# A change to a kernel

A Trainium2 kernel in Tile. Each change is traced through the code before it is run; then its result is given, and at the end why.

## The inputs

From the reference program:

~~~python
D_MODEL = 2048
BATCH = 1
SEQ = 256
DEPTH = 1
PLE_DIM = 256
N_HEADS = 16
HEAD_DIM = 128
D_ATTN = N_HEADS * HEAD_DIM
D_RNN = ((4 * D_MODEL // 3 + 255) // 256) * 256
N_RNN_BLOCKS = 16
RNN_BLOCK = D_RNN // N_RNN_BLOCKS
CONV_WIDTH = 4
LRU_C = 8.0
D_FF = ((8 * D_MODEL + 3 * 256 - 1) // (3 * 256)) * 256
Q_BLOCK = 128
EPS = 1e-6
IN_WIDTHS = (D_RNN, D_RNN, D_ATTN, D_ATTN, D_ATTN, D_MODEL, D_MODEL)
D_IN = sum(IN_WIDTHS)
IN_SPLIT_POINTS = tuple(int(v) for v in np.cumsum(IN_WIDTHS)[:-1])
kernel_name = "hybrid_rglru_stickbreaking_block"
_drawn_inputs = setup_inputs
def setup_inputs(seed: int = 0) -> dict:
    key = jax.random.key(seed)
    ks = jax.random.split(key, 24)
    f32 = jnp.float32
    def nrm(k, shape, fan_in):
        return jax.random.normal(k, shape, f32) * (fan_in ** -0.5)
    def gain(k, shape):
        return 1.0 + 0.02 * jax.random.normal(k, shape, f32)
    u = jax.random.uniform(ks[9], (DEPTH, D_RNN), f32, 0.9, 0.999)
    s = u ** (1.0 / LRU_C)
    lru_lambda = jnp.log(s) - jnp.log1p(-s)
    return {
        "x": jax.random.normal(ks[0], (BATCH, SEQ, D_MODEL), f32),
        "p": jax.random.normal(ks[1], (DEPTH, BATCH, SEQ, PLE_DIM), f32),
        "g_mix": gain(ks[2], (DEPTH, D_MODEL)),
        "w_in": nrm(ks[3], (DEPTH, D_MODEL, D_IN), D_MODEL),
        "conv_w": nrm(ks[4], (DEPTH, CONV_WIDTH, D_RNN), CONV_WIDTH),
        "conv_b": 0.02 * jax.random.normal(ks[5], (DEPTH, D_RNN), f32),
        "w_rg_a": nrm(ks[6], (DEPTH, N_RNN_BLOCKS, RNN_BLOCK, RNN_BLOCK), RNN_BLOCK),
        "b_rg_a": 0.02 * jax.random.normal(ks[7], (DEPTH, D_RNN), f32),
        "w_rg_x": nrm(ks[8], (DEPTH, N_RNN_BLOCKS, RNN_BLOCK, RNN_BLOCK), RNN_BLOCK),
        "b_rg_x": 0.02 * jax.random.normal(ks[10], (DEPTH, D_RNN), f32),
        "lru_lambda": lru_lambda,
        "q_gain": gain(ks[11], (DEPTH, HEAD_DIM)),
        "k_gain": gain(ks[12], (DEPTH, HEAD_DIM)),
        "w_rnn_out": nrm(ks[13], (DEPTH, D_RNN, D_MODEL), D_RNN),
        "w_attn_out": nrm(ks[14], (DEPTH, D_ATTN, D_MODEL), D_ATTN),
        "w_o": nrm(ks[15], (DEPTH, D_MODEL, D_MODEL), D_MODEL),
        "g_ffn": gain(ks[16], (DEPTH, D_MODEL)),
        "w_ffn_gu": nrm(ks[17], (DEPTH, D_MODEL, 2 * D_FF), D_MODEL),
        "w_ffn_down": nrm(ks[18], (DEPTH, D_FF, D_MODEL), D_FF),
        "g_ple": gain(ks[19], (DEPTH, D_MODEL)),
        "w_ple_gate": nrm(ks[20], (DEPTH, D_MODEL, D_MODEL), D_MODEL),
        "w_ple_proj": nrm(ks[21], (DEPTH, PLE_DIM, D_MODEL), PLE_DIM),
    }
def setup_inputs(seed=0):
    import zlib
    import numpy as np
    out = dict(_drawn_inputs(seed))
    spreads = {}
    factors = {'g_mix': 5.507,
     'b_rg_a': 8.0,
     'b_rg_x': 8.0,
     'q_gain': 8.0,
     'k_gain': 8.0,
     'g_ffn': 4.468,
     'g_ple': 64.0,
     'conv_b': 2.697}
    for name, (base, spread) in spreads.items():
        noise = np.random.default_rng([zlib.crc32(name.encode()), seed]).standard_normal(out[name].shape)
        drawn = base * np.exp(spread * noise) if base else spread * noise
        out[name] = __import__('jax').numpy.asarray(drawn.astype(out[name].dtype))
    for name, factor in factors.items():
        out[name] = (out[name] * factor).astype(out[name].dtype)
    return out
~~~

## The kernel

This version passes the check below.

~~~python
import math
from contextlib import ExitStack
import concourse.bass as bass
import concourse.tile as tile
from concourse import mybir
from concourse._compat import with_exitstack
F32 = mybir.dt.float32
F32R = mybir.dt.float32r
AF = mybir.ActivationFunctionType
ALU = mybir.AluOpType
P = 128
S = 256
D = 2048
DR = 2816
DA = 2048
DFF = 5632
PLE = 256
NB = 16
RB = DR // NB
HD = 128
EPS = 1e-6
KD = D // P
KR = DR // P
NPR = KR // 2
NPD = KD // 2
NHP = 8
FQ = [12, 10, 12, 10]
FQ0 = [0, 12, 22, 34]
NEG = -1e30
C_XR, C_GR, C_Q, C_K, C_V, C_GTR, C_GTA = 0, 22, 44, 60, 76, 92, 108
PC_CW, PC_CB, PC_BA, PC_BX, PC_LAM = 0, 88, 110, 132, 154
PC_GM, PC_GF, PC_GP, PC_QG, PC_KG = 176, 192, 208, 224, 225
NPC = 226
def rg_k_tiles(j):
    b0 = (P * j) // RB
    b1 = (P * j + P - 1) // RB
    k0 = (RB * b0) // P
    k1 = (RB * (b1 + 1) - 1) // P
    return list(range(k0, k1 + 1))
GATE_R_AT = {1: 0, 3: 1, 5: 2, 7: 3, 8: 4, 9: 5}
def plan():
    out = []
    def proj(c0, p):
        for e in range(2):
            m = c0 + 2 * p + e
            out.append((("in", m), [("in", k, m) for k in range(KD)]))
    def gates(p):
        t = []
        for w in ("rga", "rgx"):
            for e in range(2):
                t += [(w, k, 2 * p + e) for k in rg_k_tiles(2 * p + e)]
        if len(t) <= 16:
            out.append((("rg", p), t))
        else:
            h = len(t) // 2
            out.append((("rg", p), t[:h]))
            out.append((("rg2", p), t[h:]))
    def dense(w, m, ks, tag=0):
        out.append(((w, m, tag), [(w, k, m) for k in ks]))
    proj(C_XR, 0)
    for p in range(NPR):
        if p + 1 < NPR:
            proj(C_XR, p + 1)
        proj(C_GR, p)
        gates(p)
        if p in GATE_R_AT:
            proj(C_GTR, GATE_R_AT[p])
    for g in range(len(GATE_R_AT), NPD):
        proj(C_GTR, g)
    for m in range(KD):
        dense("ro", m, range(KR))
    for hp in range(NHP):
        proj(C_Q, hp)
        proj(C_K, hp)
        for h in range(2):
            out.append((("v", hp, h), [("in", k, C_V + 2 * hp + e)
                                       for k in range(8 * h, 8 * h + 8) for e in range(2)]))
    for p in range(4):
        proj(C_GTA, p)
    for p in range(NPD):
        dense("ao", 2 * p, range(KD))
        dense("ao", 2 * p + 1, range(KD))
        if p + 4 < NPD:
            proj(C_GTA, p + 4)
    for m in range(KD):
        dense("wo", m, range(KD))
    def gu(q):
        for f in range(FQ0[q], FQ0[q] + FQ[q], 2):
            for m in (f, f + 1, 44 + f, 45 + f):
                dense("gu", m, range(KD))
    def down(q):
        for m in range(KD):
            dense("dn", m, range(FQ0[q], FQ0[q] + FQ[q]), q)
    gu(0)
    gu(1)
    down(0)
    gu(2)
    down(1)
    gu(3)
    down(2)
    down(3)
    for p in range(NPD):
        if p % 4 == 0:
            out.append((("pp", p), [("pp", k, m) for m in range(2 * p, 2 * p + 8)
                                    for k in range(2)]))
        dense("pg", 2 * p, range(KD))
        dense("pg", 2 * p + 1, range(KD))
    return out
PLAN = plan()
def cuts_of(i, nt):
    if i == 0:
        return [0, 2, 8, nt]
    n = -(-nt // 8)
    return [round(nt * j / n) for j in range(n + 1)]
CHUNKS = []
OFFS = []
LAST = []
WTOT = 0
for _i, (_k, _t) in enumerate(PLAN):
    _c = cuts_of(_i, len(_t))
    for _a, _b in zip(_c[:-1], _c[1:]):
        CHUNKS.append((_i, _a, _b))
        OFFS.append(WTOT)
        WTOT += P * P * (_b - _a)
    LAST.append(len(CHUNKS))
class Stream:
    def __init__(self, nc, w, p32, phl, ahead_dma, ahead_split):
        self.nc, self.w = nc, w
        self.p32, self.phl = p32, phl
        self.ad, self.asp = ahead_dma, ahead_split
        self.n_dma = self.n_split = self.pos = 0
        self.raw, self.parts = {}, {}
    def dma_to(self, n):
        n = min(n, len(CHUNKS))
        while self.n_dma < n:
            j = self.n_dma
            i, a, b = CHUNKS[j]
            c = P * (b - a)
            t = self.p32.tile([P, 1024], F32, tag="w32", name=f"w32_{j}")
            src = self.w[OFFS[j]:OFFS[j] + P * c].rearrange("(p c) -> p c", p=P)
            self.nc.sync.dma_start(t[:, :c], src)
            self.raw[j] = t
            self.n_dma += 1
    def split_to(self, n):
        n = min(n, len(CHUNKS))
        self.dma_to(n)
        while self.n_split < n:
            j = self.n_split
            i, a, b = CHUNKS[j]
            t = self.raw.pop(j)
            c = P * (b - a)
            hi = self.phl.tile([P, 1024], F32R, tag="whi", name=f"whi_{j}")
            lo = self.phl.tile([P, 1024], F32R, tag="wlo", name=f"wlo_{j}")
            self.nc.scalar.activation(hi[:, :c], t[:, :c], AF.Copy)
            self.nc.vector.tensor_tensor(lo[:, :c], t[:, :c], hi[:, :c].bitcast(F32), ALU.subtract)
            res = self.parts.setdefault(i, [])
            for x in range(b - a):
                s = slice(x * P, (x + 1) * P)
                res.append((hi[:, s], lo[:, s], hi, lo, x * P))
            self.n_split += 1
    def take(self, key):
        i = self.pos
        assert PLAN[i][0] == key, (PLAN[i][0], key)
        self.pos += 1
        n = LAST[i]
        self.split_to(n)
        self.dma_to(n + self.ad)
        self.split_to(n + self.asp)
        return self.parts.pop(i)
@with_exitstack
def tile_hybrid_block(ctx: ExitStack, tc: tile.TileContext, xT: bass.AP, pT: bass.AP,
                      prm: bass.AP, w: bass.AP, out: bass.AP):
    nc = tc.nc
    cst = ctx.enter_context(tc.tile_pool(name="cst", bufs=1))
    p32 = ctx.enter_context(tc.tile_pool(name="p32", bufs=4))
    phl = ctx.enter_context(tc.tile_pool(name="phl", bufs=4))
    act = ctx.enter_context(tc.tile_pool(name="act", bufs=1))
    pps = ctx.enter_context(tc.tile_pool(name="pps", bufs=8, space=bass.MemoryType.PSUM))
    NT = {"A": (8, 1024), "B": (11, 1024), "C": (8, 512), "X": (4, 1024), "T": (13, 512)}
    cnt = [0]
    def tl(tag, dt=F32):
        cnt[0] += 1
        n, c = NT[tag]
        return act.tile([P, c], dt, tag=tag, name=f"{tag}_{cnt[0]}", bufs=n)
    def psum():
        cnt[0] += 1
        return pps.tile([P, 512], F32, tag="ps", name=f"ps_{cnt[0]}")
    def f32(ap):
        return ap.bitcast(F32)
    def tt(o, a, b, op):
        nc.vector.tensor_tensor(o, a, b, op)
    def stt(o, a, s, b, op0, op1):
        nc.vector.scalar_tensor_tensor(o, a, s, b, op0, op1)
    def actv(o, i, f, **kw):
        nc.scalar.activation(o, i, f, **kw)
    S_ = Stream(nc, w, p32, phl, 4, 2)
    def load_x(t, i):
        nc.sync.dma_start(t, xT[:, 2 * i:2 * i + 2, :].rearrange("p k s -> p (k s)"))
    prm_sb = cst.tile([P, NPC], F32, tag="prm", name="prm_sb")
    nc.scalar.dma_start(prm_sb, prm)
    xt = [tl("C") for _ in range(NPD)]
    load_x(xt[0], 0)
    S_.dma_to(1)
    load_x(xt[1], 1)
    load_x(xt[2], 2)
    S_.dma_to(2)
    for i in range(3, NPD):
        load_x(xt[i], i)
    S_.dma_to(4)
    def pc(base, j):
        return prm_sb[:, base + j:base + j + 1]
    ones = cst.tile([P, P], F32, tag="ones", name="ones")
    nc.vector.memset(ones, 1.0)
    eps_t = cst.tile([P, 1], F32, tag="eps", name="eps_t")
    nc.vector.memset(eps_t, EPS)
    one_t = cst.tile([P, 1], F32, tag="one", name="one_t")
    nc.vector.memset(one_t, 1.0)
    zero_t = cst.tile([P, 1], F32, tag="zero", name="zero_t")
    nc.vector.memset(zero_t, 0.0)
    ones_r = cst.tile([P, P], F32R, tag="onesr", name="ones_r")
    nc.vector.tensor_copy(ones_r, ones)
    tmp = tl("T")
    later_r = cst.tile([P, P], F32R, tag="laterr", name="later_r")
    nc.gpsimd.affine_select(tmp[:, :P], ones, [[-1, P]], ALU.is_gt, 0.0, base=0, channel_multiplier=1)
    nc.vector.tensor_copy(later_r, tmp[:, :P])
    ident_r = cst.tile([P, P], F32R, tag="identr", name="ident_r")
    tmp2 = tmp[:, P:2 * P]
    nc.gpsimd.affine_select(tmp2, ones, [[-1, P]], ALU.is_equal, 0.0, base=0, channel_multiplier=1)
    nc.vector.tensor_copy(ident_r, tmp2)
    zt = tl("T")
    z256 = zt[:, :256]
    nc.vector.memset(z256, 0.0)
    neg = []
    for kt in range(2):
        m = cst.tile([P, 256], F32R, tag=f"neg{kt}", name=f"neg{kt}")
        tm = zt[:, 256:] if kt else tmp[:, 256:]
        nc.gpsimd.affine_select(tm, z256, [[1, 256]], ALU.is_gt, NEG, base=-P * kt,
                                channel_multiplier=-1)
        nc.vector.tensor_copy(m, tm)
        neg.append(m)
    w1t = []
    for n in ("h", "l"):
        t = cst.tile([P, 512], F32R, tag=f"w1{n}", name=f"w1{n}")
        nc.gpsimd.memset(t.bitcast(F32), 0.0)
        w1t.append(t)
    lam = prm_sb[:, PC_LAM:PC_LAM + KR]
    sc = [cst.tile([P, KR], F32, tag=f"sc{i}", name=f"sc{i}") for i in range(6)]
    actv(sc[0], lam, AF.Abs)
    actv(sc[0], sc[0], AF.Exp, scale=-1.0)
    nc.vector.tensor_scalar(sc[1], sc[0], 2.0, None, ALU.add)
    nc.vector.reciprocal(sc[1], sc[1])
    tt(sc[0], sc[0], sc[1], ALU.mult)
    tt(sc[1], sc[0], sc[0], ALU.mult)
    nc.vector.tensor_scalar(sc[2], sc[1], 1.0 / 17.0, None, ALU.mult)
    for d in (15.0, 13.0, 11.0, 9.0, 7.0, 5.0, 3.0):
        stt(sc[2], sc[2], 1.0 / d, sc[1], ALU.add, ALU.mult)
    stt(sc[2], sc[2], 1.0, sc[0], ALU.add, ALU.mult)
    nc.vector.tensor_scalar(sc[3], lam, -1.0, 0.0, ALU.mult, ALU.max)
    stt(sc[3], sc[2], 2.0, sc[3], ALU.mult, ALU.add)
    cA = cst.tile([P, KR], F32, tag="cA", name="cA")
    cT = cst.tile([P, KR], F32, tag="cT", name="cT")
    nc.vector.tensor_scalar(cA, sc[3], -8.0, None, ALU.mult)
    nc.vector.tensor_scalar(cT, sc[3], -4.0, None, ALU.mult)
    qg = cst.tile([P, 1], F32, tag="qg", name="qg")
    nc.vector.tensor_scalar(qg, pc(PC_QG, 0), 1.0 / math.sqrt(HD), None, ALU.mult)
    def rsqrt_mean(o, ps, n):
        actv(o, ps, AF.Ln, scale=1.0 / n, bias=eps_t)
        actv(o, o, AF.Exp, scale=-0.5)
    rstd = [cst.tile([P, 256], F32, tag=f"rstd{i}", name=f"rstd{i}") for i in range(3)]
    def parts(t):
        v = t.rearrange("p (e x s) -> p e x s", e=2, x=2)
        return v[:, :, 0, :], v[:, :, 1, :]
    def pair(t):
        return t.rearrange("p (e s) -> p e s", e=2)
    def split(src, tag):
        t = tl(tag, F32R)
        hi, lo = parts(t)
        actv(hi, pair(src), AF.Copy)
        tt(lo, pair(src), f32(hi), ALU.subtract)
        return t
    def rhs(pairs, k):
        o = (k % 2) * 512
        return pairs[k // 2][:, o:o + 512]
    def mm(ps, wt, x, first, last):
        wide = lambda: nc.tensor.matmul(ps, wt[0], x, start=first, stop=last)
        low = lambda: nc.tensor.matmul(ps[:, :256], wt[1], x[:, :256], start=False, stop=False)
        if first:
            wide()
            low()
        else:
            low()
            wide()
    def mm3(o, wt, xh, xl, start, stop):
        nc.tensor.matmul(o, wt[0], xh, start=start, stop=False)
        nc.tensor.matmul(o, wt[0], xl, start=False, stop=False)
        nc.tensor.matmul(o, wt[1], xh, start=False, stop=stop)
    def evac(o, ps):
        actv(o, ps[:, 256:], AF.Copy)
        tt(o, ps[:, :256], o, ALU.add)
    def dense(keys, xs, n, mid=None):
        res = []
        for e, key in enumerate(keys):
            ps = psum()
            wt = S_.take(key)
            for k in range(n):
                mm(ps, wt[k], rhs(xs, k), k == 0, k == n - 1)
            res.append(ps)
            if e == 0 and mid is not None:
                mid()
        return res
    def dense_sum(keys, xs, n, tag, mid=None):
        t = tl(tag)
        pss = dense(keys, xs, n, mid)
        for e in range(2):
            evac(t[:, e * 256:e * 256 + 256], pss[e])
        return t
    def in_keys(c0, p):
        return [("in", c0 + 2 * p), ("in", c0 + 2 * p + 1)]
    def norm_parts(x1, acc, first, gcol, p, tag, sq=True):
        t = tl(tag, F32R)
        hi, lo = parts(t)
        for e in range(2):
            s = slice(e * 256, e * 256 + 256)
            actv(hi[:, e, :], x1[:, s], AF.Identity, scale=pc(gcol, 2 * p + e))
            stt(lo[:, e, :], x1[:, s], pc(gcol, 2 * p + e), f32(hi[:, e, :]), ALU.mult,
                ALU.subtract)
        if sq:
            norm_sq(x1, acc, first)
        return t
    def norm_sq(x1, acc, first):
        if first:
            actv(acc, x1, AF.Square)
        else:
            q = tl("T")
            actv(q, x1, AF.Square)
            tt(acc, acc, q, ALU.add)
    def norm_end(acc, r):
        pn = psum()
        for e in range(2):
            nc.tensor.matmul(pn[:, :256], ones, acc[:, e * 256:e * 256 + 256], start=(e == 0),
                             stop=(e == 1))
        rsqrt_mean(r, pn[:, :256], D)
    def scaled(t, r):
        for e in range(2):
            s = slice(e * 256, e * 256 + 256)
            tt(t[:, s], t[:, s], r, ALU.mult)
    acc0 = tl("T")
    xg = [norm_parts(xt[i], None, False, PC_GM, i, "B", False) for i in range(NPD)]
    h = []
    def norm_x():
        for i in range(NPD):
            norm_sq(xt[i], acc0, i == 0)
        norm_end(acc0, rstd[0])
    def norm_h():
        for i in range(NPD):
            for e in range(2):
                s = slice(e * 256, e * 256 + 256)
                stt(xt[i][:, s], xt[i][:, s], pc(PC_GM, 2 * i + e), rstd[0], ALU.mult, ALU.mult)
            h.append(split(xt[i], "A"))
    xc, xcs, gel, y, gtr = {}, {}, {}, [], [None] * NPD
    def from_h(c0, p, tag, early=False, mid=None):
        t = dense_sum(in_keys(c0, p), xg if early else h, KD, tag, mid)
        if early:
            scaled(t, rstd[0])
        return t
    def rnn_x(p, early=False, mid=None):
        s_ = from_h(C_XR, p, "T", early, mid)
        t = tl("T")
        for e in range(2):
            j = 2 * p + e
            o = e * 256
            actv(t[:, o:o + 256], s_[:, o:o + 256], AF.Identity, scale=pc(PC_CW, 3 * KR + j),
                 bias=pc(PC_CB, j))
            for d in range(1, 4):
                stt(t[:, o + d:o + 256], s_[:, o:o + 256 - d], pc(PC_CW, (3 - d) * KR + j),
                    t[:, o + d:o + 256], ALU.mult, ALU.add)
        xc[p] = t
        xcs[p] = split(t, "X")
    def rnn_g(p, early=False):
        g = from_h(C_GR, p, "T", early)
        actv(g, g, AF.Gelu_apprx_tanh)
        gel[p] = g
    def rnn_gates(p):
        i = S_.pos
        wts = S_.take(("rg", p))
        if PLAN[i + 1][0] == ("rg2", p):
            wts = wts + S_.take(("rg2", p))
        n = 0
        pss = []
        for _ in range(2):
            ps = psum()
            for e in range(2):
                ks = rg_k_tiles(2 * p + e)
                for x, k in enumerate(ks):
                    t = rhs(xcs, k)
                    mm3(ps[:, e * 256:e * 256 + 256], wts[n], t[:, :256], t[:, 256:], x == 0,
                        x == len(ks) - 1)
                    n += 1
            pss.append(ps)
        r, i_, a = tl("T"), tl("T"), tl("T")
        for e in range(2):
            s = slice(e * 256, e * 256 + 256)
            actv(r[:, s], pss[0][:, s], AF.Sigmoid, bias=pc(PC_BA, 2 * p + e))
        for e in range(2):
            s = slice(e * 256, e * 256 + 256)
            actv(i_[:, s], pss[1][:, s], AF.Sigmoid, bias=pc(PC_BX, 2 * p + e))
        for e in range(2):
            s = slice(e * 256, e * 256 + 256)
            actv(a[:, s], r[:, s], AF.Exp, scale=cA[:, 2 * p + e:2 * p + e + 1])
        for e in range(2):
            s = slice(e * 256, e * 256 + 256)
            actv(r[:, s], r[:, s], AF.Tanh, scale=cT[:, 2 * p + e:2 * p + e + 1])
        nc.vector.tensor_scalar(r, r, -1.0, 1e-30, ALU.mult, ALU.max)
        actv(r, r, AF.Sqrt)
        tt(i_, i_, xc[p], ALU.mult)
        stt(r, a, 1.0, r, ALU.add, ALU.mult)
        tt(i_, i_, r, ALU.mult)
        for e in range(2):
            s = slice(e * 256, e * 256 + 256)
            nc.vector.tensor_tensor_scan(r[:, s], a[:, s], i_[:, s], 0.0, ALU.mult, ALU.add)
        tt(r, r, gel[p], ALU.mult)
        y.append(split(r, "B"))
    def gate_r(g):
        t = from_h(C_GTR, g, "C")
        actv(t, t, AF.Sigmoid)
        gtr[g] = t
    rnn_x(0, True, norm_x)
    for p in range(NPR):
        if p + 1 < NPR:
            rnn_x(p + 1, p == 0, norm_h if p == 0 else None)
        rnn_g(p, p == 0)
        rnn_gates(p)
        if p in GATE_R_AT:
            gate_r(GATE_R_AT[p])
    for g in range(len(GATE_R_AT), NPD):
        gate_r(g)
    for p in range(NPD):
        t = dense_sum([("ro", 2 * p + e, 0) for e in range(2)], y, KR, "T")
        tt(gtr[p], t, gtr[p], ALU.mult)
    mix_r = gtr
    qs, ks, vs, zst, ost = {}, {}, {}, {}, []
    def qk_a(t):
        sq = tl("T")
        actv(sq, t, AF.Square)
        sh, sl = tl("T", F32R), tl("T", F32R)
        actv(sh, sq, AF.Copy)
        tt(sl, sq, f32(sh), ALU.subtract)
        return t, sh, sl
    def qk_b(st, gain):
        t, sh, sl = st
        pn = psum()
        nc.tensor.matmul(pn, ones_r, sh, start=True, stop=False)
        nc.tensor.matmul(pn, ones_r, sl, start=False, stop=True)
        r = tl("T")
        rsqrt_mean(r, pn, HD)
        stt(t, t, gain, r, ALU.mult, ALU.mult)
        return split(t, "X")
    def v_proj(hp, mid):
        pa, pb = psum(), psum()
        for hf in range(2):
            if hf:
                mid()
            wt = S_.take(("v", hp, hf))
            for x in range(8):
                k = 8 * hf + x
                _, _, hi, lo, off = wt[2 * x]
                wh, wl = hi[:, off:off + 256], lo[:, off:off + 256]
                xx = rhs(h, k)
                for t, ps in enumerate((pa, pb)):
                    xh, xl = xx[:, t * P:t * P + P], xx[:, 256 + t * P:256 + t * P + P]
                    o = ps[:, :256]
                    nc.tensor.matmul(o, xh, wh, start=(k == 0), stop=False)
                    nc.tensor.matmul(o, xh, wl, start=False, stop=False)
                    nc.tensor.matmul(o, xl, wh, start=False, stop=(k == KD - 1))
        t = tl("B", F32R)
        hi, lo = parts(t)
        for e, ps in enumerate((pa, pb)):
            actv(hi[:, e, :], ps[:, :256], AF.Copy)
            tt(lo[:, e, :], ps[:, :256], f32(hi[:, e, :]), ALU.subtract)
        vs[hp] = t
    Z3 = [P, 768]
    def z3(dt, tag):
        cnt[0] += 1
        return act.tile(Z3, dt, tag=tag, name=f"{tag}_{cnt[0]}", bufs=1)
    def halves(ps1):
        return ps1.rearrange("p (h q) -> p h q", h=2)[:, :, P:]
    def part1(t):
        return t[:, 512:].rearrange("p (h q) -> p h q", h=2)
    def att_z(hp):
        qt, kt_ = qs.pop(hp), ks.pop(hp)
        pss = []
        for kt in range(2):
            ps = psum()
            for e in range(2):
                o = ps[:, e * 256:e * 256 + 256]
                q_, k_ = rhs([qt], e), rhs([kt_], e)
                c = kt * P
                nc.tensor.matmul(o, ident_r, neg[kt], start=True, stop=False)
                mm3(o, (k_[:, c:c + P], k_[:, 256 + c:256 + c + P]), q_[:, :256], q_[:, 256:],
                    False, True)
            pss.append(ps)
        zz = [(pss[0], lambda t: t[:, :512]), (halves(pss[1]), part1)]
        e_, nk = z3(F32, "ze"), z3(F32, "znk")
        for zp, v in zz:
            actv(v(e_), zp, AF.Abs)
        actv(e_, e_, AF.Exp, scale=-1.0)
        actv(e_, e_, AF.Ln, bias=one_t)
        for zp, v in zz:
            stt(v(nk), zp, 0.0, v(e_), ALU.max, ALU.add)
        nh, nl = z3(F32R, "znh"), z3(F32R, "znl")
        actv(nh, nk, AF.Copy)
        tt(nl, nk, f32(nh), ALU.subtract)
        for zp, v in zz:
            stt(v(e_), zp, 0.0, v(e_), ALU.min, ALU.subtract)
        zst[hp] = (e_, nh, nl)
    def att_e(hp):
        ls, nh, nl = zst.pop(hp)
        p0, p1 = psum(), psum()
        nc.tensor.matmul(p0, later_r, nh[:, :512], start=True, stop=False)
        nc.tensor.matmul(p0, later_r, nl[:, :512], start=False, stop=False)
        o = halves(p0)
        nc.tensor.matmul(o, ones_r, part1(nh), start=False, stop=False)
        nc.tensor.matmul(o, ones_r, part1(nl), start=False, stop=True)
        nc.tensor.matmul(p1[:, :256], later_r, nh[:, 512:], start=True, stop=False)
        nc.tensor.matmul(p1[:, :256], later_r, nl[:, 512:], start=False, stop=True)
        tt(ls[:, :512], ls[:, :512], p0, ALU.subtract)
        tt(ls[:, 512:], ls[:, 512:], p1[:, :256], ALU.subtract)
        actv(ls, ls, AF.Exp)
        wh, wl = tl("T", F32R), tl("T", F32R)
        w1h, w1l = w1t
        actv(wh, ls[:, :512], AF.Copy)
        actv(halves(w1h), part1(ls), AF.Copy)
        tt(wl, ls[:, :512], f32(wh), ALU.subtract)
        tt(halves(w1l), part1(ls), f32(halves(w1h)), ALU.subtract)
        zst[hp] = ((wh, wl), (w1h, w1l))
    def att_o(hp):
        ws = zst.pop(hp)
        vt = vs.pop(hp)
        ps = psum()
        for e in range(2):
            o = ps[:, e * 256:e * 256 + 256]
            s = slice(e * 256, e * 256 + 256)
            for kt in range(2):
                v_ = rhs([vt], kt)
                c = e * P
                mm3(o, (v_[:, c:c + P], v_[:, 256 + c:256 + c + P]), ws[kt][0][:, s],
                    ws[kt][1][:, s], kt == 0, kt == 1)
        ost.append(split(ps, "B"))
    gta = {}
    def gate_a(g, mid=None):
        t = from_h(C_GTA, g, "T", mid=mid)
        actv(t, t, AF.Sigmoid)
        gta[g] = t
    qa, ka = {}, {}
    def norm_q(hp):
        qs[hp] = qk_b(qa.pop(hp), qg)
    def norm_k(hp):
        ks[hp] = qk_b(ka.pop(hp), pc(PC_KG, 0))
    for hp in range(NHP):
        qa[hp] = qk_a(from_h(C_Q, hp, "T", mid=(lambda: att_z(hp - 1)) if hp else None))
        ka[hp] = qk_a(from_h(C_K, hp, "T", mid=lambda: norm_q(hp)))
        if hp:
            att_e(hp - 1)
        v_proj(hp, lambda: norm_k(hp))
        if hp:
            att_o(hp - 1)
    gate_a(0, lambda: att_z(NHP - 1))
    gate_a(1)
    att_e(NHP - 1)
    gate_a(2)
    att_o(NHP - 1)
    gate_a(3)
    mix = []
    for p in range(NPD):
        t = dense_sum([("ao", 2 * p + e, 0) for e in range(2)], ost, KD, "T")
        g = gta.pop(p)
        tt(t, t, g, ALU.mult)
        tt(t, t, mix_r[p], ALU.add)
        if p + 4 < NPD:
            gate_a(p + 4)
        mix.append(split(t, "B" if p < 3 else "A"))
    def add_to(t, pss):
        for e in range(2):
            o = t[:, e * 256:e * 256 + 256]
            tt(o, pss[e][:, 256:], o, ALU.add)
            tt(o, pss[e][:, :256], o, ALU.add)
    x1, hg = [], []
    acc = tl("T")
    for p in range(NPD):
        xr = tl("C")
        load_x(xr, p)
        add_to(xr, dense([("wo", 2 * p + e, 0) for e in range(2)], mix, KD))
        x1.append(xr)
        hg.append(norm_parts(xr, acc, p == 0, PC_GF, p, "B"))
    norm_end(acc, rstd[1])
    acts = {}
    def gu(q):
        res = []
        for i, f in enumerate(range(FQ0[q], FQ0[q] + FQ[q], 2)):
            g = dense_sum([("gu", f + e, 0) for e in range(2)], hg, KD, "T")
            scaled(g, rstd[1])
            actv(g, g, AF.Silu)
            u = dense_sum([("gu", 44 + f + e, 0) for e in range(2)], hg, KD, "T")
            scaled(u, rstd[1])
            tt(u, u, g, ALU.mult)
            res.append(split(u, "A" if q % 2 == 0 or i >= 3 else "B"))
        acts[q] = res
    def down(q, last=None):
        a = acts.pop(q)
        for p in range(NPD):
            add_to(x1[p], dense([("dn", 2 * p + e, q) for e in range(2)], a, FQ[q]))
            if last is not None:
                last(p)
    gu(0)
    gu(1)
    down(0)
    gu(2)
    down(1)
    gu(3)
    down(2)
    hg3 = []
    acc2 = tl("T")
    pt = tl("T")
    nc.sync.dma_start(pt, pT.rearrange("p k s -> p (k s)"))
    pts = [split(pt, "X")]
    down(3, lambda p: hg3.append(norm_parts(x1[p], acc2, p == 0, PC_GP, p, "B")))
    norm_end(acc2, rstd[2])
    ppw = None
    for p in range(NPD):
        if p % 4 == 0:
            ppw = S_.take(("pp", p))
        pp = tl("T")
        for e in range(2):
            ps = psum()
            for k in range(2):
                mm(ps, ppw[4 * (p % 4) + 2 * e + k], rhs(pts, k), k == 0, k == 1)
            evac(pp[:, e * 256:e * 256 + 256], ps)
        for e in range(2):
            s = slice(e * 256, e * 256 + 256)
            ps = dense([("pg", 2 * p + e, 0)], hg3, KD)[0]
            t = tl("T")[:, :256]
            evac(t, ps)
            tt(t, t, rstd[2], ALU.mult)
            actv(t, t, AF.Sigmoid)
            tt(t, t, pp[:, s], ALU.mult)
            tt(t, t, x1[p][:, s], ALU.add)
            nc.sync.dma_start(out[:, 2 * p + e, :], t)
    assert S_.pos == len(PLAN)
def _pack_weights(np, mats):
    blocks = []
    for j, a, e in CHUNKS:
        tiles = PLAN[j][1][a:e]
        b = np.empty((P, len(tiles), P), np.float32)
        for i, (wn, k, m) in enumerate(tiles):
            b[:, i, :] = mats[wn][k * P:(k + 1) * P, m * P:(m + 1) * P]
        blocks.append(b.reshape(-1))
    return np.concatenate(blocks)
def kernel(x, p, g_mix, w_in, conv_w, conv_b, w_rg_a, b_rg_a, w_rg_x, b_rg_x, lru_lambda,
           q_gain, k_gain, w_rnn_out, w_attn_out, w_o, g_ffn, w_ffn_gu, w_ffn_down, g_ple,
           w_ple_gate, w_ple_proj):
    import numpy as np
    import concourse.bacc as _bacc
    import concourse.tile as _tile
    from concourse.bass_utils import run_bass_kernel_spmd as _run
    def arr(a):
        return np.asarray(a)
    def block_diag(wb):
        wb = arr(wb)[0]
        full = np.zeros((DR, DR), np.float32)
        for n in range(NB):
            full[n * RB:(n + 1) * RB, n * RB:(n + 1) * RB] = wb[n]
        return full
    mats = {"in": arr(w_in)[0], "rga": block_diag(w_rg_a), "rgx": block_diag(w_rg_x),
            "ro": arr(w_rnn_out)[0], "ao": arr(w_attn_out)[0], "wo": arr(w_o)[0],
            "gu": arr(w_ffn_gu)[0], "dn": arr(w_ffn_down)[0], "pg": arr(w_ple_gate)[0],
            "pp": arr(w_ple_proj)[0]}
    def cols(v):
        return arr(v).reshape(-1, P).T
    prm = np.concatenate(
        [cols(arr(conv_w)[0, i]) for i in range(4)]
        + [cols(conv_b), cols(b_rg_a), cols(b_rg_x), cols(lru_lambda), cols(g_mix), cols(g_ffn),
           cols(g_ple), cols(q_gain), cols(k_gain)], axis=1)
    def feat_major(a, kt):
        return np.ascontiguousarray(a.T.reshape(kt, P, S).transpose(1, 0, 2))
    ins = [("xT", feat_major(arr(x)[0], KD)), ("pT", feat_major(arr(p)[0, 0], 2)),
           ("prm", np.ascontiguousarray(prm)), ("w", _pack_weights(np, mats))]
    nc = _bacc.Bacc("TRN2", target_bir_lowering=False, num_devices=1)
    arrays, args = {}, []
    for name, a in ins:
        arrays[f"in_{name}_dram"] = a
        args.append(nc.dram_tensor(f"in_{name}_dram", a.shape, mybir.dt.from_np(a.dtype),
                                   kind="ExternalInput").ap())
    args.append(nc.dram_tensor("out_0_dram", (P, KD, S), F32, kind="ExternalOutput").ap())
    with _tile.TileContext(nc) as tc:
        tile_hybrid_block(tc, *args)
    r = _run(nc, [arrays], core_ids=[0])
    o = r.results[0]["out_0_dram"]
    return np.ascontiguousarray(o.transpose(1, 0, 2).reshape(D, S).T).reshape(1, S, D)
~~~

## The check

Each version is built for the chip and then run in the instruction-level simulator with its race detector on. The run must end, and the outputs must be finite and agree with the reference within bounds. A version can fail by a data race, a semaphore race, a deadlock, NaN or inf, wrong values, a read of memory that it has not written, or a refusal by the build. The simulator fills memory that was never written with NaN and refuses most reads of bytes that still belong to an earlier tile. Tile gives a tile its slot at its first write; tiles of one tag take their slots in the order in which the code first writes them, while other ready work may be reordered; a deadlock over slots is found when the kernel is built.

## Change 1, to the kernel above

~~~diff
--- before.py
+++ after.py
@@ -151,7 +151,7 @@
             c = P * (b - a)
             hi = self.phl.tile([P, 1024], F32R, tag="whi", name=f"whi_{j}")
             lo = self.phl.tile([P, 1024], F32R, tag="wlo", name=f"wlo_{j}")
-            self.nc.scalar.activation(hi[:, :c], t[:, :c], AF.Copy)
+            self.hi_ins = self.nc.scalar.activation(hi[:, :c], t[:, :c], AF.Copy)
             self.nc.vector.tensor_tensor(lo[:, :c], t[:, :c], hi[:, :c].bitcast(F32), ALU.subtract)
             res = self.parts.setdefault(i, [])
             for x in range(b - a):
@@ -219,6 +219,11 @@
     nc.vector.memset(zero_t, 0.0)
     ones_r = cst.tile([P, P], F32R, tag="onesr", name="ones_r")
     nc.vector.tensor_copy(ones_r, ones)
+    w1t = []
+    for n in ("h", "l"):
+        t = cst.tile([P, 512], F32R, tag=f"w1{n}", name=f"w1{n}")
+        nc.gpsimd.memset(t.bitcast(F32), 0.0)
+        w1t.append(t)
     tmp = tl("T")
     later_r = cst.tile([P, P], F32R, tag="laterr", name="later_r")
     nc.gpsimd.affine_select(tmp[:, :P], ones, [[-1, P]], ALU.is_gt, 0.0, base=0, channel_multiplier=1)
@@ -238,29 +243,6 @@
                                 channel_multiplier=-1)
         nc.vector.tensor_copy(m, tm)
         neg.append(m)
-    w1t = []
-    for n in ("h", "l"):
-        t = cst.tile([P, 512], F32R, tag=f"w1{n}", name=f"w1{n}")
-        nc.gpsimd.memset(t.bitcast(F32), 0.0)
-        w1t.append(t)
-    lam = prm_sb[:, PC_LAM:PC_LAM + KR]
-    sc = [cst.tile([P, KR], F32, tag=f"sc{i}", name=f"sc{i}") for i in range(6)]
-    actv(sc[0], lam, AF.Abs)
-    actv(sc[0], sc[0], AF.Exp, scale=-1.0)
-    nc.vector.tensor_scalar(sc[1], sc[0], 2.0, None, ALU.add)
-    nc.vector.reciprocal(sc[1], sc[1])
-    tt(sc[0], sc[0], sc[1], ALU.mult)
-    tt(sc[1], sc[0], sc[0], ALU.mult)
-    nc.vector.tensor_scalar(sc[2], sc[1], 1.0 / 17.0, None, ALU.mult)
-    for d in (15.0, 13.0, 11.0, 9.0, 7.0, 5.0, 3.0):
-        stt(sc[2], sc[2], 1.0 / d, sc[1], ALU.add, ALU.mult)
-    stt(sc[2], sc[2], 1.0, sc[0], ALU.add, ALU.mult)
-    nc.vector.tensor_scalar(sc[3], lam, -1.0, 0.0, ALU.mult, ALU.max)
-    stt(sc[3], sc[2], 2.0, sc[3], ALU.mult, ALU.add)
-    cA = cst.tile([P, KR], F32, tag="cA", name="cA")
-    cT = cst.tile([P, KR], F32, tag="cT", name="cT")
-    nc.vector.tensor_scalar(cA, sc[3], -8.0, None, ALU.mult)
-    nc.vector.tensor_scalar(cT, sc[3], -4.0, None, ALU.mult)
     qg = cst.tile([P, 1], F32, tag="qg", name="qg")
     nc.vector.tensor_scalar(qg, pc(PC_QG, 0), 1.0 / math.sqrt(HD), None, ALU.mult)
     def rsqrt_mean(o, ps, n):
@@ -344,19 +326,46 @@
         for e in range(2):
             s = slice(e * 256, e * 256 + 256)
             tt(t[:, s], t[:, s], r, ALU.mult)
+    cA = cst.tile([P, KR], F32, tag="cA", name="cA")
+    cT = cst.tile([P, KR], F32, tag="cT", name="cT")
+    def decay_scales():
+        lam = prm_sb[:, PC_LAM:PC_LAM + KR]
+        sc = [cst.tile([P, KR], F32, tag=f"sc{i}", name=f"sc{i}") for i in range(4)]
+        actv(sc[0], lam, AF.Abs)
+        actv(sc[0], sc[0], AF.Exp, scale=-1.0)
+        nc.vector.tensor_scalar(sc[1], sc[0], 2.0, None, ALU.add)
+        nc.vector.reciprocal(sc[1], sc[1])
+        tt(sc[0], sc[0], sc[1], ALU.mult)
+        tt(sc[1], sc[0], sc[0], ALU.mult)
+        nc.vector.tensor_scalar(sc[2], sc[1], 1.0 / 17.0, None, ALU.mult)
+        for d in (15.0, 13.0, 11.0, 9.0, 7.0, 5.0, 3.0):
+            stt(sc[2], sc[2], 1.0 / d, sc[1], ALU.add, ALU.mult)
+        stt(sc[2], sc[2], 1.0, sc[0], ALU.add, ALU.mult)
+        nc.vector.tensor_scalar(sc[3], lam, -1.0, 0.0, ALU.mult, ALU.max)
+        stt(sc[3], sc[2], 2.0, sc[3], ALU.mult, ALU.add)
+        nc.vector.tensor_scalar(cA, sc[3], -8.0, None, ALU.mult)
+        nc.vector.tensor_scalar(cT, sc[3], -4.0, None, ALU.mult)
+    warm = psum()
+    for i in range(14):
+        nc.tensor.matmul(warm, ones_r, w1t[0], start=True, stop=True)
     acc0 = tl("T")
-    xg = [norm_parts(xt[i], None, False, PC_GM, i, "B", False) for i in range(NPD)]
+    xg = []
+    for i in range(NPD):
+        xg.append(norm_parts(xt[i], None, False, PC_GM, i, "B", False))
+        if i in (0, 3, NPD - 1):
+            S_.split_to(1 + (i + 1) // 4)
     h = []
     def norm_x():
-        for i in range(NPD):
-            norm_sq(xt[i], acc0, i == 0)
-        norm_end(acc0, rstd[0])
+        with tc.issue_after(S_.hi_ins.ins):
+            for i in range(NPD):
+                norm_sq(xt[i], acc0, i == 0)
+        decay_scales()
     def norm_h():
-        for i in range(NPD):
-            for e in range(2):
-                s = slice(e * 256, e * 256 + 256)
-                stt(xt[i][:, s], xt[i][:, s], pc(PC_GM, 2 * i + e), rstd[0], ALU.mult, ALU.mult)
-            h.append(split(xt[i], "A"))
+        i = len(h)
+        for e in range(2):
+            s = slice(e * 256, e * 256 + 256)
+            stt(xt[i][:, s], xt[i][:, s], pc(PC_GM, 2 * i + e), rstd[0], ALU.mult, ALU.mult)
+        h.append(split(xt[i], "A"))
     xc, xcs, gel, y, gtr = {}, {}, {}, [], [None] * NPD
     def from_h(c0, p, tag, early=False, mid=None):
         t = dense_sum(in_keys(c0, p), xg if early else h, KD, tag, mid)
@@ -376,8 +385,8 @@
                     t[:, o + d:o + 256], ALU.mult, ALU.add)
         xc[p] = t
         xcs[p] = split(t, "X")
-    def rnn_g(p, early=False):
-        g = from_h(C_GR, p, "T", early)
+    def rnn_g(p, early=False, mid=None):
+        g = from_h(C_GR, p, "T", early, mid)
         actv(g, g, AF.Gelu_apprx_tanh)
         gel[p] = g
     def rnn_gates(p):
@@ -425,10 +434,15 @@
         actv(t, t, AF.Sigmoid)
         gtr[g] = t
     rnn_x(0, True, norm_x)
+    norm_end(acc0, rstd[0])
     for p in range(NPR):
         if p + 1 < NPR:
-            rnn_x(p + 1, p == 0, norm_h if p == 0 else None)
-        rnn_g(p, p == 0)
+            rnn_x(p + 1, p < 2, norm_h if p < 2 else None)
+            if p < 2:
+                norm_h()
+        rnn_g(p, p < 2, norm_h if p < 2 else None)
+        if p < 2:
+            norm_h()
         rnn_gates(p)
         if p in GATE_R_AT:
             gate_r(GATE_R_AT[p])
@@ -592,12 +606,12 @@
         add_to(xr, dense([("wo", 2 * p + e, 0) for e in range(2)], mix, KD))
         x1.append(xr)
         hg.append(norm_parts(xr, acc, p == 0, PC_GF, p, "B"))
-    norm_end(acc, rstd[1])
     acts = {}
-    def gu(q):
+    def gu(q, mid=None):
         res = []
         for i, f in enumerate(range(FQ0[q], FQ0[q] + FQ[q], 2)):
-            g = dense_sum([("gu", f + e, 0) for e in range(2)], hg, KD, "T")
+            g = dense_sum([("gu", f + e, 0) for e in range(2)], hg, KD, "T",
+                          mid if i == 0 else None)
             scaled(g, rstd[1])
             actv(g, g, AF.Silu)
             u = dense_sum([("gu", 44 + f + e, 0) for e in range(2)], hg, KD, "T")
@@ -611,7 +625,7 @@
             add_to(x1[p], dense([("dn", 2 * p + e, q) for e in range(2)], a, FQ[q]))
             if last is not None:
                 last(p)
-    gu(0)
+    gu(0, lambda: norm_end(acc, rstd[1]))
     gu(1)
     down(0)
     gu(2)
@@ -624,7 +638,6 @@
     nc.sync.dma_start(pt, pT.rearrange("p k s -> p (k s)"))
     pts = [split(pt, "X")]
     down(3, lambda p: hg3.append(norm_parts(x1[p], acc2, p == 0, PC_GP, p, "B")))
-    norm_end(acc2, rstd[2])
     ppw = None
     for p in range(NPD):
         if p % 4 == 0:
@@ -639,6 +652,8 @@
             s = slice(e * 256, e * 256 + 256)
             ps = dense([("pg", 2 * p + e, 0)], hg3, KD)[0]
             t = tl("T")[:, :256]
+            if p == 0 and e == 0:
+                norm_end(acc2, rstd[2])
             evac(t, ps)
             tt(t, t, rstd[2], ALU.mult)
             actv(t, t, AF.Sigmoid)
@@ -691,7 +706,7 @@
         args.append(nc.dram_tensor(f"in_{name}_dram", a.shape, mybir.dt.from_np(a.dtype),
                                    kind="ExternalInput").ap())
     args.append(nc.dram_tensor("out_0_dram", (P, KD, S), F32, kind="ExternalOutput").ap())
-    with _tile.TileContext(nc) as tc:
+    with _tile.TileContext(nc, schedule_with_timeline_sim=True) as tc:
         tile_hybrid_block(tc, *args)
     r = _run(nc, [arrays], core_ids=[0])
     o = r.results[0]["out_0_dram"]
~~~

### Trace

1. The diff, hunk by hunk.
 - `Stream.split_to`: keeps the ScalarE instruction in `self.hi_ins`.
 - Constants: the `w1t` memsets move ahead of `tmp`; the `sc`, `cA`, `cT` block leaves this place.
 - Middle: `decay_scales()` with four `sc` tiles; a `warm` PSUM tile with 14 matmuls; `split_to` calls between the `xg` tiles; `norm_x` loses its `norm_end`, gains `issue_after` and `decay_scales()`; `norm_h` handles one index per call.
 - `rnn_g` gains `mid`.
 - Driver: `norm_end(acc0, rstd[0])` after `rnn_x(0, True, norm_x)`; early paths for `p < 2`; `norm_h` calls spread out.
 - `gu` gains `mid`; `norm_end(acc, rstd[1])` moves into it.
 - `norm_end(acc2, rstd[2])` moves into the last loop.
 - `TileContext(nc, schedule_with_timeline_sim=True)`.

2. `hi_ins`. Is it set before `S_.hi_ins.ins` is read? `S_.split_to(1 + (i + 1) // 4)` runs at i = 0, 3, 7 with targets 1, 2, 3, so chunk 0 sets it. `cuts_of(0, 16)` is [0, 2, 8, 16], three chunks, and `S_.dma_to(4)` has already issued their loads. The `whi` and `wlo` tags have 4 slots each and hold 3 tiles. That closes.

3. Does `issue_after` close a cycle? In `rnn_x(0)`, `take(("in", 0))` has n = 3, then `split_to(5)`. Chunk 4 takes chunk 0's slot, so its `Copy` waits for the first matmuls, which need `xg` and chunk 0. The squares of `norm_x` queue behind that `Copy` on ScalarE. The matmuls of key ("in", 0) read neither `acc0` nor any square, so the edge points one way only.

4. The `w1t` move and `warm`. `nc.tensor.matmul(warm, ones_r, w1t[0], start=True, stop=True)` reads `ones_r`, written by `tensor_copy`, and `w1t[0]`, written by `memset` over all 512 columns. Both writes come earlier. The output is [128, 512] fp32, 2 KiB, exactly one bank, in SBUF-to-PSUM form as the engine requires. Nobody reads `warm`; the bits it sets in the bank matter only to a group without a start. The next owner begins with `start=True`, and the Trainium skill's PSUM page says that clears the bits over the bank for the quadrants written. The later writes of `w1h` in `att_e` follow these reads. This closes.

5. `cA`, `cT`. The first readers are in `rnn_gates(0)`, `scale=cA[...]`. `decay_scales()` is called from `norm_x`, inside `rnn_x(0)`, earlier in the code. Indices used are `sc[0]` to `sc[3]`, and four tiles are made. `lam` reads `prm_sb`, loaded at the start.

6. `norm_h` count. It is called for p = 0 in the mid of `rnn_x(1)` (h length 1), after it (2), in the mid of `rnn_g(0)` (3), after it (4). For p = 1: 5, 6, 7, 8. The first reader of `h` is `gate_r(0)` at p = 1, since `GATE_R_AT` has 1: 0, after the eighth call. At p = 1, `rnn_x(2, True, ...)` and `rnn_g(1, True, ...)` use `xg`. `rnn_x(3)` at p = 2 reads the full `h`. No index goes past 7.

7. Tag B with `xg` living longer. `xg` takes 8 of 11 slots; `y[0]`, `y[1]`, `y[2]` take three more. `y[3]` takes `xg[0]`'s slot, and its last read is in `rnn_g(1)`. That closes. Tag C: `gtr[0]` is the ninth C tile and takes `xt[0]`'s slot, whose last read is `split(xt[0], "A")` in the first `norm_h`. That closes too.

8. `rstd[0]`. Who writes it before its first read? The writer is `rsqrt_mean(r, pn[:, :256], D)` in `norm_end`. The old `norm_x` ended with `norm_end(acc0, rstd[0])`, and `norm_x` ran as `mid` inside `dense`, between the two output columns. The new `norm_x` runs `norm_sq` eight times and then `decay_scales()`; neither writes `rstd[0]`.
 The call now stands in the driver: `rnn_x(0, True, norm_x)` then `norm_end(acc0, rstd[0])`. Inside `rnn_x(0, True, norm_x)`, the first line is `s_ = from_h(C_XR, p, "T", early, mid)`. The body of `from_h`, where the diff changes nothing, is `dense_sum(...)` followed by `if early:` and `scaled(t, rstd[0])`.
 With `early` True, `scaled` traces `tt(t[:, s], t[:, s], r, ALU.mult)` for e = 0 and 1, with r being `rstd[0]`, all 256 columns.

9. Could a different line have filled `rstd[0]`? `rstd` is made by `cst.tile([P, 256], F32, tag=f"rstd{i}", ...)` with no memset. The other `norm_end` calls name `rstd[1]` and `rstd[2]` and come much later. `norm_h`, the other early user, only reads it. Could the scheduler move the write ahead of the read? Dependencies come from the order in which accesses are traced: the read comes first, so the later write of `rstd[0]` becomes a write after that read. Reordering ready work cannot turn it round. The multiply for p = 0 therefore reads 1 KiB per partition that no instruction has written. The fault does not hang on timing.

10. What would follow from the values? If the read were let through, it would return the NaN fill, and `s_`, `xc[0]` and the recurrence would carry it on. The read itself comes before that, and the tile does not even have a slot, since its first write comes later.

11. `rstd[1]`. In `gu(0, ...)`, the `mid` goes to the first `dense_sum` at i = 0, runs after column e = 0, and precedes `scaled(g, rstd[1])`. That order is right. `gu(1)` to `gu(3)` pass None and only read it.

12. `rstd[2]`. At p = 0, e = 0, `norm_end(acc2, rstd[2])` comes after `dense` and before `tt(t, t, rstd[2], ALU.mult)`. `acc2` stays live a little longer beside `pp` and `t`, well under the 13 T slots. One more PSUM tile beside the open `ps` leaves banks free. This one closes.

13. `schedule_with_timeline_sim=True` changes how the order is picked. What it does inside is not printed, and the finding of step 8 holds under any order that respects traced dependencies.

14. Weighing. The moves for `rstd[1]` and `rstd[2]` stay ahead of their reads. The one for `rstd[0]` lands after `scaled` in `rnn_x(0)`, on every schedule. The forecast is that the version stops at a read of `rstd[0]` before anything has written it. NaN on the way is the second possibility, and a refusal by the builder of a tile without a writer is the third.

Verdict before the run: it reads memory that it has not written, or goes out of bounds (chance of passing: 3 in 100).

### Result

The version read memory that it had not written, or went out of bounds.

~~~text
RuntimeError: Attempt to read data for sbuf tensor rstd0_131 (id: 33) accessed memory that's uninitialized
~~~

## Trying a fix

Steps 8 and 9 found it: `rstd0_131` in the message is the tile of `rstd[0]`, and 131 and id 33 only label it. A repair has to trace its `norm_end` before the first `scaled`; inside `from_h` it still follows both output columns, as the change intended.

~~~diff
--- before.py
+++ after.py
@@ -371,4 +371,6 @@
         t = dense_sum(in_keys(c0, p), xg if early else h, KD, tag, mid)
         if early:
+            if c0 == C_XR and p == 0:
+                norm_end(acc0, rstd[0])
             scaled(t, rstd[0])
         return t
@@ -435,5 +437,4 @@
         gtr[g] = t
     rnn_x(0, True, norm_x)
-    norm_end(acc0, rstd[0])
     for p in range(NPR):
         if p + 1 < NPR:
~~~

`norm_x` completes `acc0` in the middle of the first `dense`, so `norm_end` now writes `rstd[0]` before every reader. It runs once, and its one PSUM tile fits in the 8 banks beside the two column tiles. The T tiles stay as many. The B and C slots that live longer, the 14 `warm` matmuls and the schedule option have not yet been carried through a whole run; a hidden fault there is the remaining risk. Chance of passing: 88 in 100.

The patched version passed the check.

The run confirms that with `norm_end(acc0, rstd[0])` traced inside `from_h`, ahead of `scaled`, the kernel passes; no chip run was made. The patch cures the fault. The call still follows both columns' matmuls and evacuations, so no part of the change is given up. The `warm` matmuls and the schedule option passed only together with the rest; no run tested either alone.

## Why change 1 failed

The rule that decides is that a tile is written before it is read. It comes from the check's own terms, and the message bears it out. In the kernel before the change, `norm_end` stood at the end of `norm_x`, which ran as `mid`, and so protected `scaled`. A chip would be harmed too: by the code, the multiply takes whatever bytes lie in that buffer, and `s_`, `xc[0]` and the recurrence carry them on.

The trace in hindsight. Step 8 decided it by following `early` from `rnn_x` through `from_h` to `scaled`. Step 9 ruled out another writer, and its 1 KiB is 256 × 4 bytes. The split targets 1, 2, 3, the eight `norm_h` calls and the 8 + 3 slots of tag B recount correctly, and the patched version, which keeps them, passed. Step 10's "the tile does not even have a slot" is a guess: the message gives the tensor an id at the read, but shows nothing of how its slot came about. The result settles step 14's doubt: the build did not refuse the tile, and the uninitialized read stopped the run before any NaN was reported. Step 13 rightly rested nothing on the unprinted scheduler code.

To carry over. When a call that first writes a shared tile is moved out of a callback and placed after the enclosing function, open that function and check whether it already reads the tile before it returns.
